# A change to a kernel

A Trainium2 kernel in Tile. Each change is traced through the code before it is run; then its result is given, and at the end why.

## The inputs

From the reference program:

~~~python
D_MODEL = 1024
BATCH = 1
SEQ = 256
DEPTH = 4
N_MIXERS = 3
BLOCK = 128
ROPE_THETA = 10000.0
NORM_EPS = 1e-6
A_HEADS = 8
A_HEAD_DIM = D_MODEL // (2 * A_HEADS)
A_V_DIM = 2 * A_HEAD_DIM
A_IN = 4 * A_HEADS * A_HEAD_DIM + A_HEADS * A_V_DIM
B_HEADS = 16
B_HEAD_DIM = D_MODEL // B_HEADS
B_IN = 3 * B_HEADS * B_HEAD_DIM
C_HEADS = 16
C_KV_HEADS = 2
C_GROUP = C_HEADS // C_KV_HEADS
C_HEAD_DIM = 64
WINDOW = 128
C_IN = (C_HEADS + 2 * C_KV_HEADS) * C_HEAD_DIM
ROPE_DIM = 64
FFN_HIDDEN = -(-8 * D_MODEL // (3 * 256)) * 256
N_A = (DEPTH + 2) // 3
N_B = (DEPTH + 1) // 3
N_C = DEPTH // 3
kernel_name = "hybrid_diff_stickbreak_swasink_trunk"
_drawn_inputs = setup_inputs
def setup_inputs(seed: int = 0) -> dict:
    key = jax.random.key(seed)
    ks = jax.random.split(key, 16)
    f32 = jnp.float32
    def dense(k, shape, fan_in):
        return jax.random.normal(k, shape, f32) * (fan_in ** -0.5)
    x = jax.random.normal(ks[0], (BATCH, SEQ, D_MODEL), f32)
    positions = jnp.broadcast_to(jnp.arange(SEQ, dtype=jnp.int32)[None, :], (BATCH, SEQ))
    norm_gains = 1.0 + 0.02 * jax.random.normal(ks[1], (DEPTH, 4, D_MODEL), f32)
    a_w_in = dense(ks[2], (N_A, D_MODEL, A_IN), D_MODEL)
    a_w_out = dense(ks[3], (N_A, A_HEADS * A_V_DIM, D_MODEL), A_HEADS * A_V_DIM)
    a_lambda = 0.1 * jax.random.normal(ks[4], (N_A, 4, A_HEAD_DIM), f32)
    a_subln = 1.0 + 0.02 * jax.random.normal(ks[5], (N_A, A_V_DIM), f32)
    b_w_in = dense(ks[6], (N_B, D_MODEL, B_IN), D_MODEL)
    b_w_out = dense(ks[7], (N_B, B_HEADS * B_HEAD_DIM, D_MODEL), B_HEADS * B_HEAD_DIM)
    c_w_in = dense(ks[8], (N_C, D_MODEL, C_IN), D_MODEL)
    c_w_out = dense(ks[9], (N_C, C_HEADS * C_HEAD_DIM, D_MODEL), C_HEADS * C_HEAD_DIM)
    c_sinks = 0.5 * jax.random.normal(ks[10], (N_C, C_HEADS), f32)
    ffn_w_gate = dense(ks[11], (DEPTH, D_MODEL, FFN_HIDDEN), D_MODEL)
    ffn_w_up = dense(ks[12], (DEPTH, D_MODEL, FFN_HIDDEN), D_MODEL)
    ffn_w_down = dense(ks[13], (DEPTH, FFN_HIDDEN, D_MODEL), FFN_HIDDEN)
    return {"x": x, "positions": positions, "norm_gains": norm_gains,
            "a_w_in": a_w_in, "a_w_out": a_w_out, "a_lambda": a_lambda, "a_subln": a_subln,
            "b_w_in": b_w_in, "b_w_out": b_w_out,
            "c_w_in": c_w_in, "c_w_out": c_w_out, "c_sinks": c_sinks,
            "ffn_w_gate": ffn_w_gate, "ffn_w_up": ffn_w_up, "ffn_w_down": ffn_w_down}
def setup_inputs(seed=0):
    import zlib
    import numpy as np
    out = dict(_drawn_inputs(seed))
    spreads = {}
    factors = {'c_sinks': 3.939}
    for name, (base, spread) in spreads.items():
        noise = np.random.default_rng([zlib.crc32(name.encode()), seed]).standard_normal(out[name].shape)
        drawn = base * np.exp(spread * noise) if base else spread * noise
        out[name] = __import__('jax').numpy.asarray(drawn.astype(out[name].dtype))
    for name, factor in factors.items():
        out[name] = (out[name] * factor).astype(out[name].dtype)
    return out
~~~

## The kernel

This version passes the check below.

~~~python
import math
from contextlib import ExitStack
import concourse.bass as bass
import concourse.tile as tile
from concourse import mybir
from concourse._compat import with_exitstack
from concourse.masks import make_identity
F32 = mybir.dt.float32
F32R = mybir.dt.float32r
BF16 = mybir.dt.bfloat16
I32 = mybir.dt.int32
U16 = mybir.dt.uint16
AF = mybir.ActivationFunctionType
ALU = mybir.AluOpType
AX = mybir.AxisListType
PSUM = bass.MemoryType.PSUM
P = 128
D = 1024
KT = D // P
DEPTH = 4
EPS = 1e-6
HIDDEN = 2816
NCH = HIDDEN // 256
NEG = -1.0e30
SCALE = 0.125
THETA = 10000.0
RING = 11
STAGE = 4
AHEAD = 3
LAG = 8
TMP = 8
STEPS = 4
WARM = 30
BANKS = {"tp": 1, "mm": 1, "acc": 2}
COLUMN_NS = 1.0 / 2.4
class Emitter:
    def __init__(self, load_dma, split, n_units, edges):
        self.t = 0.0
        self.load_dma, self.split, self.n, self.edges = load_dma, split, n_units, edges
        self.issued = self.loaded = 0
        self.pos = [0, 0]
        self.ring = {}
        self.events = set()
        self.limit = 0
        self.tasks = []
    def spawn(self, gen):
        self.tasks.append([self.t, gen, None])
    def set(self, key):
        self.events.add(key)
    def fetch(self, n):
        while self.issued < min(n, self.n):
            self.load_dma(self.issued)
            self.issued += 1
    def advance(self):
        free = self.pos[1] + RING
        while self.loaded < min((self.pos[0] + AHEAD if self.pos[0] else 2), free, self.limit):
            self.fetch(self.loaded + STAGE)
            self.ring[self.loaded] = self.split(self.loaded)
            self.loaded += 1
    def run_task(self, task):
        while True:
            try:
                what = task[1].send(None)
            except StopIteration:
                return False
            if what[0] == "d":
                task[0] = self.t + what[1]
                return True
            if what[0] == "e" and what[1] not in self.events:
                task[2] = what[1]
                return True
    def run_main(self, m):
        s = m["s"]
        value = None
        if m["want"] == "w":
            u = self.pos[s]
            value = self.ring[u]
            self.pos[s] += 1
            if s == 1:
                self.ring.pop(u)
            m["want"] = None
        try:
            what = m["gen"].send(value)
        except StopIteration:
            m["done"] = True
            return
        if what[0] == "d":
            m["ready"] = self.t + what[1]
            m["want"] = None
        elif what[0] == "e":
            m["want"] = what[1]
        else:
            m["want"] = "w"
    def can(self, m):
        if m["done"]:
            return False
        if m["want"] is None:
            return True
        if m["want"] == "w":
            s = m["s"]
            lag = self.pos[0] - self.pos[1]
            return self.pos[s] in self.ring and (lag < LAG if s == 0 else lag > 0)
        return m["want"] in self.events
    def run(self, gens):
        mains = [dict(s=s, gen=g, ready=0.0, want=None, done=False) for s, g in enumerate(gens)]
        while True:
            self.advance()
            ran = False
            for task in list(self.tasks):
                if task[2] is not None and task[2] in self.events:
                    task[2] = None
                if task[2] is None and task[0] <= self.t:
                    if not self.run_task(task):
                        self.tasks.remove(task)
                    ran = True
                    break
            if ran:
                continue
            behind = any(self.pos[1] < w <= self.pos[0] for w in self.edges)
            order = mains[::-1] if behind else mains
            if self.pos[1] == 0:
                order = sorted(order, key=lambda m: m["want"] is not None)
            for m in order:
                if self.can(m) and m["ready"] <= self.t:
                    self.run_main(m)
                    ran = True
                    break
            if ran:
                continue
            times = [x[0] for x in self.tasks if x[2] is None] + [m["ready"] for m in mains if self.can(m)]
            if not times:
                assert all(m["done"] for m in mains) and not self.tasks, "the emission is stuck"
                return
            self.t = max(self.t, min(times))
@with_exitstack
def trunk_kernel(ctx, tc, x, positions, norm_gains, a_w_in, a_w_out, a_lambda, a_subln, b_w_in, b_w_out,
                 c_w_in, c_w_out, c_sinks, w_gate, w_up, w_down, out, depth=DEPTH):
    nc = tc.nc
    cst = ctx.enter_context(tc.tile_pool(name="cst", bufs=1))
    ringp = ctx.enter_context(tc.tile_pool(name="ringp", bufs=RING))
    stagep = ctx.enter_context(tc.tile_pool(name="stagep", bufs=STAGE))
    wk = ctx.enter_context(tc.tile_pool(name="wk", bufs=2))
    sm = ctx.enter_context(tc.tile_pool(name="sm", bufs=2))
    ps = ctx.enter_context(tc.tile_pool(name="ps", bufs=1, space=PSUM))
    def bank(tag, s, shape, name):
        return ps.tile(shape, F32, tag=f"{tag}{s}", name=name, bufs=BANKS[tag])
    class Start:
        def __init__(self, engine):
            self.engine, self.on = engine, True
        def __getattr__(self, op):
            call = getattr(self.engine, op)
            def run(*args, **kw):
                i = call(*args, **kw)
                return tc.keep_in_program_order(i) if self.on else i
            return run
    act, dve, pool, pe = (Start(e) for e in (nc.scalar, nc.vector, nc.gpsimd, nc.tensor))
    units, edges = [], []
    def cols_unit(w, kt0, n_kt, c0, n):
        units.append([(0, n_kt * n, w[kt0 * P:(kt0 + n_kt) * P, c0:c0 + n].rearrange("(k p) n -> p k n", p=P), n_kt, n)])
    def chunk512(w, c0):
        for u in range(4):
            cols_unit(w, 2 * u, 2, c0, 512)
    def chunk256(w, c0):
        for u in range(2):
            cols_unit(w, 4 * u, 4, c0, 256)
    def rows_unit(w, kt):
        units.append([(0, 1024, w[kt * P:(kt + 1) * P, :].rearrange("(k p) n -> p k n", p=P), 1, 1024)])
    def gate_up(i, c):
        for u in range(4):
            rows = slice(2 * u * P, (2 * u + 2) * P)
            cols = slice(256 * c, 256 * c + 256)
            units.append([
                (j * 256, 512, w[i, rows, cols].rearrange("(k p) n -> p k n", p=P), 2, 256)
                for j, w in enumerate((w_gate, w_up))])
    def downs(c):
        return range(c - 1, c) if 0 < c < NCH - 2 else range(NCH - 3, NCH) if c == NCH - 1 else ()
    for i in range(depth):
        kind, inst = i % 3, i // 3
        if kind in (0, 1):
            w_in, w_out = (a_w_in[inst], a_w_out[inst]) if kind == 0 else (b_w_in[inst], b_w_out[inst])
            for g in range(2):
                for part in range(3):
                    chunk512(w_in, part * 1024 + 512 * g)
        else:
            w_in, w_out = c_w_in[inst], c_w_out[inst]
            chunk256(w_in, 1024)
            for g in range(4):
                chunk256(w_in, 256 * g)
        edges.append(len(units))
        for kt in range(KT):
            rows_unit(w_out, kt)
        for c in range(NCH):
            gate_up(i, c)
            for d in downs(c):
                for j in range(2):
                    rows_unit(w_down[i], 2 * d + j)
        edges.append(len(units))
    staged = {}
    def load_dma(u):
        t = stagep.tile([P, 1024], F32, tag="stage", name=f"stage_{u}")
        parts = units[u]
        if len(parts) == 1:
            _, _, src, n_kt, n = parts[0]
            nc.sync.dma_start(t.rearrange("p (k n) -> p k n", n=n), src)
        else:
            tv = t.rearrange("p (k g n) -> p k g n", g=2, n=256)
            for j, (_, _, src, _, _) in enumerate(parts):
                nc.sync.dma_start(tv[:, :, j, :], src)
        staged[u] = t
    def split(u):
        t = staged.pop(u)
        hi = ringp.tile([P, 1024], F32R, tag="hi", name=f"hi_{u}")
        lo = ringp.tile([P, 1024], F32R, tag="lo", name=f"lo_{u}")
        act.activation(hi, t, AF.Copy)
        dve.tensor_tensor(lo, t, hi.bitcast(F32), ALU.subtract)
        return hi, lo
    em = Emitter(load_dma, split, len(units), edges)
    zero = wk.tile([P, P], BF16, tag="t2k", name="zero", bufs=TMP)
    dve.memset(zero, 0.0)
    warm = bank("acc", 0, [P, P], "warm")
    for _ in range(WARM):
        nc.tensor.matmul(warm, zero, zero, start=True, stop=True)
    pos_i = sm.tile([P, 2], I32, name="pos_i", bufs=1)
    nc.scalar.dma_start(pos_i, positions.rearrange("b (s p) -> p (b s)", p=P))
    rows = wk.tile([P, P], F32, tag="t2k", name="rows", bufs=TMP)
    nc.scalar.dma_start(rows, norm_gains.rearrange("l n (k p) -> (l n k) p", p=P))
    xs = [cst.tile([P, D], F32, name=f"x_{s}") for s in range(2)]
    for h in range(2):
        nc.sync.dma_start(xs[0][:, 512 * h:512 * h + 512], x[0, 0:P, 512 * h:512 * h + 512])
    em.fetch(2)
    nc.sync.dma_start(xs[1], x[0, P:2 * P, :])
    subr = wk.tile([2, P], F32, tag="t2k", name="subr", bufs=TMP)
    lam_in = wk.tile([P, 2, 2, 2, 64], F32, tag="t2k", name="lam_in", bufs=TMP)
    nsink = sm.tile([P, 16], F32, name="nsink", bufs=1)
    nc.scalar.dma_start(subr, a_subln)
    nc.scalar.dma_start(lam_in, a_lambda.rearrange("i (a b) d -> (i a b d)", b=2).partition_broadcast(P))
    nc.scalar.dma_start(nsink, c_sinks[0].partition_broadcast(P))
    inv = sm.tile([P, 32], F32, name="inv", bufs=1)
    mhalf = sm.tile([P, 8], F32, name="mhalf", bufs=1)
    quarter = sm.tile([P, 1], F32, name="quarter", bufs=1)
    pool.memset(quarter, math.pi / 2)
    act.activation(sm.tile([P, 1], F32, tag="preload", name="preload", bufs=1), quarter, AF.Sin)
    for j in range(32):
        pool.memset(inv[:, j:j + 1], THETA ** (-2.0 * j / 64))
    pool.memset(mhalf, -0.5)
    ident = cst.tile([P, P], F32, name="ident")
    make_identity(nc, ident)
    identb = cst.tile([P, P], BF16, name="identb")
    pool.tensor_copy(identb, ident)
    masks = {n: cst.tile([P, P], BF16, name=f"mask_{n}") for n in ("causal", "strict", "before")}
    for n, op, sign in (("causal", ALU.is_ge, 1), ("strict", ALU.is_gt, 1), ("before", ALU.is_gt, -1)):
        m = masks[n]
        pool.memset(m, 0.0)
        pool.affine_select(out=m, in_=m, compare_op=op, fill=NEG, base=0, pattern=[[-sign, P]], channel_multiplier=sign)
    reset = cst.tile([P, 256], F32, name="reset")
    pool.memset(reset, 0.0)
    pool.memset(reset[:, 255:256], 1.0)
    tpg = bank("acc", 1, [P, P], "tp_gain")
    nc.tensor.transpose(tpg, rows, ident)
    gains = cst.tile([P, P], F32, name="gains")
    gsub = sm.tile([P, 2], F32, name="gsub", bufs=1)
    lam_init = [0.8 - 0.6 * math.exp(-0.3 * i) for i in (0, 3)]
    nlam = sm.tile([P, 2], F32, name="nlam", bufs=1)
    cosf = cst.tile([P, 2, 64], F32, name="cosf")
    sinf = cst.tile([P, 2, 64], F32, name="sinf")
    def tables():
        magic = 12582912.0
        posf = sm.tile([P, 2], F32, name="posf", bufs=1)
        r, k, kh, kl, c = (wk.tile([P, 64], F32, tag="t2k", name=f"rt_{n}", bufs=TMP) for n in ("r", "k", "kh", "kl", "c"))
        dve.tensor_copy(posf, pos_i)
        for s in range(2):
            dve.tensor_scalar(r[:, 32 * s:32 * s + 32], inv, posf[:, s:s + 1], None, ALU.mult)
        dve.tensor_scalar(k, r, 1.0 / (2 * math.pi), magic, ALU.mult, ALU.add)
        dve.tensor_scalar(k, k, -magic, None, ALU.add)
        dve.tensor_scalar(kh, k, 1.0 / 2048, magic, ALU.mult, ALU.add)
        dve.tensor_scalar(kh, kh, -magic, 2048.0, ALU.add, ALU.mult)
        yield
        dve.tensor_tensor(kl, k, kh, ALU.subtract)
        yield
        p0 = math.floor(2 * math.pi * 2.0 ** 9) / 2.0 ** 9
        p1 = math.floor((2 * math.pi - p0) * 2.0 ** 21) / 2.0 ** 21
        p2 = 2 * math.pi - p0 - p1
        for kk, pc in ((kh, p0), (kl, p0), (kh, p1), (kl, p1), (k, p2)):
            dve.scalar_tensor_tensor(r, kk, -pc, r, ALU.mult, ALU.add)
            yield
        lim = 3.1415925
        dve.tensor_scalar(r, r, lim, -lim, ALU.min, ALU.max)
        yield
        act.activation(c, r, AF.Abs)
        rv = r.rearrange("p (s n) -> p s n", s=2)
        cv = c.rearrange("p (s n) -> p s n", s=2)
        for h in range(2):
            act.activation(cosf[:, :, 32 * h:32 * h + 32], cv, AF.Sin, bias=quarter, scale=-1.0)
        act.activation(sinf[:, :, 0:32], rv, AF.Sin, scale=-1.0)
        act.activation(sinf[:, :, 32:64], rv, AF.Sin)
    def scalars():
        lsum = sm.tile([P, 4], F32, tag="lsum", name="lsum", bufs=1)
        lprod = wk.tile([P, 4, 64], F32, tag="t2k", name="lprod", bufs=TMP)
        lv = lam_in.rearrange("p i a b d -> p (i a) b d")
        pool.tensor_tensor(lprod, lv[:, :, 0, :], lv[:, :, 1, :], ALU.mult)
        dve.tensor_reduce(lsum, lprod, AX.X, ALU.add)
        act.activation(lsum, lsum, AF.Exp)
        for j in range(2):
            pool.tensor_scalar(nlam[:, j:j + 1], lsum[:, 2 * j + 1:2 * j + 2], lsum[:, 2 * j:2 * j + 1], -lam_init[j],
                                    ALU.subtract, ALU.add)
        pool.tensor_scalar(nsink, nsink, -1.0, None, ALU.mult)
        tps = bank("acc", 1, [P, 2], "tp_sub")
        nc.tensor.transpose(tps, subr, ident[:2, :2])
        for j in range(2):
            dve.tensor_scalar(gsub[:, j:j + 1], tps[:, j:j + 1], 1.0 - lam_init[j], None, ALU.mult)
    rope_tables = tables()
    next(rope_tables)
    dve.tensor_copy(gains, tpg)
    for _ in range(3):
        next(rope_tables)
    def mm(o, a, b, start, stop, f32=False):
        pe.matmul(o, a, b, start=start, stop=stop)
        n = 1
        for d in o.shape[1:]:
            n *= d
        em.t += n * COLUMN_NS * (4 if f32 else 1)
    def mm3(o, ah, al, bh, bl, first, last):
        mm(o, ah, bh, first, False)
        mm(o, ah, bl, False, False)
        mm(o, al, bh, False, last)
    def transpose(o, i):
        pe.transpose(o, i, ident)
        em.t += P * COLUMN_NS * 4
    def rstd_of(name, s, ss, more=EPS, extra=None):
        u = sm.tile([P, 1], F32, tag=f"u{s}", name=f"u_{name}")
        r = sm.tile([P, 1], F32, tag=f"r{s}", name=f"r_{name}", bufs=3)
        pool.tensor_scalar(u, ss, more, extra, ALU.add, *([ALU.add] if extra else []))
        pool.tensor_tensor(r, u, mhalf[:, 0:1], ALU.pow)
        return r
    def first_halves(s, tps, gs, th, tl, name):
        ys = []
        for half in range(2):
            y = wk.tile([P, 4, P], F32, tag="t2k", name=f"y_{name}_{half}", bufs=TMP)
            dve.tensor_tensor(y, tps[half], gs[half].unsqueeze(2).to_broadcast([P, 4, P]), ALU.mult)
            ys.append(y)
            if s == 0:
                next(rope_tables)
        for half in range(2):
            hs = slice(4 * half, 4 * half + 4)
            act.activation(th[:, hs, :], ys[half], AF.Copy)
            dve.tensor_tensor(tl[:, hs, :], ys[half], th[:, hs, :].bitcast(F32), ALU.subtract)
            if s == 0:
                for _ in rope_tables if half else range(2):
                    next(rope_tables, None)
                em.limit = half + 1
                em.advance()
        em.limit = len(units)
    def pre_norm(s, n, name):
        ss = sm.tile([P, 1], F32, tag=f"ss{s}", name=f"ss_{name}")
        th = wk.tile([P, KT, P], F32R, tag=f"xh{s}", name=f"xh_{name}", bufs=1)
        tl = wk.tile([P, KT, P], F32R, tag=f"xl{s}", name=f"xl_{name}", bufs=1)
        tps, gs = [], []
        for half in range(2):
            tp = bank(("tp", "mm")[half], s, [P, 4, P], f"tp_{name}_{half}")
            for j in range(4):
                kt = 4 * half + j
                transpose(tp[:, j, :], xs[s][:, kt * P:(kt + 1) * P])
            tps.append(tp)
            gs.append(gains[:, n * KT + 4 * half:n * KT + 4 * half + 4])
        if act.on:
            first_halves(s, tps, gs, th, tl, name)
        else:
            for half in range(2):
                for j in range(4):
                    act.activation(th[:, 4 * half + j, :], tps[half][:, j, :], AF.Copy, scale=gs[half][:, j:j + 1])
                for j in range(4):
                    kt = 4 * half + j
                    dve.scalar_tensor_tensor(tl[:, kt, :], tps[half][:, j, :], gs[half][:, j:j + 1], th[:, kt, :].bitcast(F32),
                                             ALU.mult, ALU.subtract)
        junk = wk.tile([P, D], BF16, tag="junk", name=f"junk_{name}", bufs=1)
        act.activation(junk, xs[s], AF.Square, scale=1.0 / 32, accum_out=ss)
        return th, tl, rstd_of(name, s, ss)
    def load_gain(i, n):
        t = wk.tile([P, D], F32, tag="gain", name=f"gain_{i}_{n}")
        nc.sync.dma_start(t, norm_gains[i, n].partition_broadcast(P))
        return t
    gain_tiles = {}
    def gain_of(i, n):
        if (i, n) not in gain_tiles:
            gain_tiles[i, n] = load_gain(i, n)
        return gain_tiles[i, n]
    def post_norm(s, acc, gain, name):
        ss = sm.tile([P, 2], F32, tag=f"ssp{s}", name=f"ssp_{name}")
        junk = wk.tile([P, D], BF16, tag="junk", name=f"junk_{name}", bufs=1)
        mg = [wk.tile([P, 512], F32, tag="t2k", name=f"mg_{name}{h}", bufs=TMP) for h in range(2)]
        for h in range(2):
            act.activation(junk[:, h * 512:(h + 1) * 512], acc[h], AF.Square, scale=1.0 / 32, accum_out=ss[:, h:h + 1])
        r = rstd_of(name, s, ss[:, 0:1], ss[:, 1:2], EPS)
        for h in range(2):
            dve.tensor_tensor(mg[h], acc[h], gain[:, h * 512:(h + 1) * 512], ALU.mult)
        for h in range(2):
            cs = slice(h * 512, (h + 1) * 512)
            dve.scalar_tensor_tensor(xs[s][:, cs], mg[h], r, xs[s][:, cs], ALU.mult, ALU.add)
    def rows_product(acc, ah, al, w, first, last):
        cols = [slice(h * 512, (h + 1) * 512) for h in range(2)]
        if last:
            for h, cs in enumerate(cols):
                mm3(acc[h], ah, al, w[0][:, cs], w[1][:, cs], first, last)
        else:
            for v in range(2):
                for h, cs in enumerate(cols):
                    mm(acc[h], ah, w[v][:, cs], first and v == 0, False)
            for h, cs in enumerate(cols):
                mm(acc[h], al, w[0][:, cs], False, False)
    def out_proj(s, oT, name, last):
        acc = None
        for kt in range(KT):
            yield ("e", (name, "o", kt))
            w = yield ("w",)
            if acc is None:
                yield ("e", (name, "s", last))
                acc = [bank("acc", s, [P, 512], f"acc_{name}_{h}") for h in range(2)]
            oh, ol = (t[:, kt % 4, :] for t in oT[kt // 4])
            rows_product(acc, oh, ol, w, kt == 0, kt == KT - 1)
        return acc
    def project(s, xn, n, units_, name, first, tag="mm"):
        b = bank("acc" if first else tag, s, [P, n], f"mm_{name}")
        per = KT // units_
        for u in range(units_):
            w = yield ("w",)
            js = [(per * u + j, slice(j * n, (j + 1) * n)) for j in range(per)]
            for kt, cs in js:
                for v in range(2):
                    mm(b, xn[0][:, kt, :], w[v][:, cs], kt == 0 and v == 0, False)
            for kt, cs in js:
                mm(b, xn[1][:, kt, :], w[0][:, cs], False, kt == KT - 1)
        return b
    def rope(b, n, cr, sr, name, outs=None):
        t1 = wk.tile([P, n, 64], F32, tag="t2k", name=f"t1_{name}", bufs=TMP)
        t2 = wk.tile([P, n, 64], F32, tag="t2k", name=f"t2_{name}", bufs=TMP)
        bv = b.rearrange("p (h d) -> p h d", d=64)
        dve.tensor_tensor(t1, bv, cr.unsqueeze(1).to_broadcast([P, n, 64]), ALU.mult)
        b4 = b.rearrange("p (h a d) -> p h a d", a=2, d=32)[:, :, ::-1, :]
        s4 = sr.rearrange("p (a d) -> p a d", a=2).unsqueeze(1).to_broadcast([P, n, 2, 32])
        dve.tensor_tensor(t2.rearrange("p h (a d) -> p h a d", a=2), b4, s4, ALU.mult)
        for o in (outs or [t1]):
            dve.tensor_tensor(o, t1, t2, ALU.add)
        return t1
    def scaled_tables(s, r, name):
        tabs = {}
        for which in "kq":
            tabs[which] = [wk.tile([P, 64], F32, tag=f"{n}{which}{s}", name=f"{n}{which}_{name}", bufs=1) for n in ("cr", "sr")]
            for t, f in zip(tabs[which], (cosf, sinf)):
                if which == "k":
                    dve.tensor_scalar(t, f[:, s, :], r, None, ALU.mult)
                else:
                    dve.tensor_scalar(t, f[:, s, :], r, SCALE, ALU.mult, ALU.mult)
        return tabs
    def four_transposes(s, src, dst, name):
        tp = bank("tp", s, [P, 4, P], name)
        for j in range(4):
            transpose(tp[:, j, :], src[:, j * P:(j + 1) * P])
        act.activation(dst, tp, AF.Copy)
    kT, V = {}, {}
    def queries(s, n, name):
        return wk.tile([P, n, P], F32, tag=f"qT{s}", name=f"qT_{name}", bufs=1)
    def score_banks(s, n, name):
        return [bank("acc", s, [P, 2, n], f"sc_{name}{j}") for j in range(2)]
    def score_products(s, sc, q, k, mask):
        for p in range(2):
            for kb in range(s + 1):
                for j in range(2):
                    hs = slice(64 * j, 64 * j + 64)
                    mm(sc[j][:, p, kb * P:(kb + 1) * P], q(p)[hs], k(p, kb)[hs], p == 0 and kb == 0, False, True)
        for j in range(2):
            kbs = [kb for kb in range(s + 1) if mask(kb) is not None]
            for kb in kbs:
                mm(sc[j][:, :, kb * P:(kb + 1) * P], identb, mask(kb).unsqueeze(1).to_broadcast([P, 2, P]), False, kb == kbs[-1])
    def by_dma(src, n, name):
        planes = wk.tile([P, 2, n * P], U16, tag="t2k", name=f"hp_{name}", bufs=TMP)
        pool.tensor_copy(planes, src.bitcast(U16).rearrange("p (n w) -> p w n", w=2))
        turned = wk.tile([P, 2, n, P], U16, tag="t2k", name=f"hq_{name}", bufs=TMP)
        nc.sync.dma_start_transpose(turned.rearrange("p w b t -> p (w b) t"), planes.rearrange("p w n -> p (w n)"))
        return turned
    def words(dst, turned):
        pool.tensor_copy(dst.bitcast(U16).rearrange("p b (t w) -> p w b t", w=2), turned)
    def two_groups(s, name):
        return [[wk.tile([P, 4, P], F32R, tag=f"o{p}{s}", name=f"o{p}_{name}{g}") for p in "hl"] for g in range(2)]
    def split_rows(oT, sl, src, scale=None):
        hi, lo = oT[0][:, sl, :], oT[1][:, sl, :]
        if scale is None:
            act.activation(hi, src, AF.Copy)
            dve.tensor_tensor(lo, src, hi.bitcast(F32), ALU.subtract)
        else:
            act.activation(hi, src, AF.Copy, scale=scale)
            dve.scalar_tensor_tensor(lo, src, scale, hi.bitcast(F32), ALU.mult, ALU.subtract)
    def layer_a(s, i, xn):
        inst = i // 3
        name = f"a{i}{s}"
        nk = s + 1
        tabs = scaled_tables(s, xn[2], name)
        oT = two_groups(s, name)
        wT, st, qT = {}, {}, {}
        def turned(chunk, g, which):
            t = rope(chunk, 8, *tabs[which], f"{name}{g}{which}")
            yield ("d", 2000)
            dst = None
            if which == "k":
                dst = kT[g, s] = wk.tile([P, 4, P], F32, tag=f"kT{g}{s}", name=f"kT_{name}{g}", bufs=1)
            else:
                dst = qT[g] = queries(s, 4, f"{name}{g}")
            four_transposes(s, t.rearrange("p h d -> p (h d)"), dst, f"tt_{name}{g}{which}")
            em.set((name, which, g))
            if which == "k":
                yield from scores(g)
        def scores(g):
            yield ("e", (name, "q", g))
            if s:
                yield ("e", (f"a{i}0", "k", g))
            yield ("d", 700)
            wT[g] = wk.tile([P, 4, nk, P], F32, tag=f"wT{s}", name=f"wT_{name}{g}", bufs=1)
            l = st[g] = sm.tile([P, 2, 4], F32, tag=f"l{s}", name=f"l_{name}{g}", bufs=2)
            el = st[g, "el"] = sm.tile([P, 4], F32, tag=f"el{s}", name=f"el_{name}{g}", bufs=2)
            ws = {}
            for step in range(3):
                if step < 2:
                    h0 = 2 * step
                    hs = slice(h0, h0 + 2)
                    sc = score_banks(s, nk * P, f"{name}{g}{h0}")
                    score_products(s, sc, lambda p: qT[g][:, h0 + p, :], lambda p, kb: kT[g, kb][:, h0 + p, :],
                                   lambda kb: masks["causal"] if kb == s else None)
                    nm = sm.tile([P, 2, 2], F32, tag=f"nm{s}", name=f"nm_{name}{g}{h0}")
                    e = [wk.tile([P, 2, nk * P], F32, tag="t2k", name=f"e{c}_{name}{g}{h0}", bufs=TMP) for c in range(2)]
                    if step:
                        em.set((name, "s", g))
                    for c in range(2):
                        dve.tensor_reduce(nm[:, c, :], sc[c], AX.X, ALU.max, negate=True)
                    for c in range(2):
                        for h in range(2):
                            act.activation(e[c][:, h, :], sc[c][:, h, :], AF.Exp, bias=nm[:, c, h:h + 1],
                                                 accum_out=l[:, c, h0 + h:h0 + h + 1])
                    r = sm.tile([P, 2], F32, tag=f"rl{s}", name=f"rl_{name}{g}{h0}")
                    dve.reciprocal(r, l[:, 1, hs])
                    dve.scalar_tensor_tensor(r, r, nlam[:, inst:inst + 1], l[:, 0, hs], ALU.mult, ALU.mult)
                    w = ws[step] = wk.tile([P, 2, nk * P], F32, tag=f"as{s}", name=f"w_{name}{g}{h0}", bufs=STEPS)
                    for h in range(2):
                        dve.scalar_tensor_tensor(w[:, h, :], e[1][:, h, :], r[:, h:h + 1], e[0][:, h, :], ALU.mult, ALU.add)
                    yield ("d", 3500)
                if step > 0:
                    if step == 2:
                        yield ("d", 1500)
                    tp = bank("tp", s, [P, 2, nk, P], f"tw_{name}{g}{step}")
                    for h in range(2):
                        for kb in range(nk):
                            transpose(tp[:, h, kb, :], ws[step - 1][:, h, kb * P:(kb + 1) * P])
                    act.activation(wT[g][:, 2 * step - 2:2 * step], tp, AF.Copy)
                    yield ("d", 300)
            lv = l[:, 0, :]
            dve.scalar_tensor_tensor(el, lv, EPS, lv, ALU.mult, ALU.mult)
            em.set((name, "w", g))
        def values(g):
            yield ("e", (name, "w", g))
            if s:
                yield ("e", (f"a{i}0", "v", g))
            yield ("d", 500)
            o = bank("tp", s, [P, 4, P], f"pv_{name}{g}")
            for h in range(4):
                for kb in range(nk):
                    mm(o[:, h, :], wT[g][:, h, kb, :], V[g, kb][:, h * P:(h + 1) * P], kb == 0, kb == nk - 1, True)
            ss = sm.tile([P, 4], F32, tag=f"os{s}", name=f"os_{name}{g}")
            junk = wk.tile([P, D], BF16, tag="junk", name=f"junk_{name}{g}", bufs=1)
            for h in range(4):
                act.activation(junk[:, h * P:(h + 1) * P], o[:, h, :], AF.Square, accum_out=ss[:, h:h + 1])
            dve.scalar_tensor_tensor(ss, ss, 1.0 / P, st[g, "el"], ALU.mult, ALU.add)
            pool.tensor_tensor(ss, ss, mhalf[:, 0:4], ALU.pow)
            on = wk.tile([P, 4, P], F32, tag="t2k", name=f"on_{name}{g}", bufs=TMP)
            dve.tensor_tensor(on, o, ss.unsqueeze(2).to_broadcast([P, 4, P]), ALU.mult)
            yield ("d", 4200)
            tp = bank("tp", s, [P, 4, P], f"to_{name}{g}")
            for h in range(4):
                transpose(tp[:, h, :], on[:, h, :])
            split_rows(oT[g], slice(0, 4), tp, gsub[:, inst:inst + 1])
            yield ("d", 900)
            for h in range(4):
                em.set((name, "o", 4 * g + h))
        for g in range(2):
            for which in "qkv":
                chunk = yield from project(s, xn, 512, 4, f"{name}{g}{which}", g == 0 and which == "q")
                if which == "v":
                    V[g, s] = wk.tile([P, 512], F32, tag=f"V{g}{s}", name=f"V_{name}{g}", bufs=1)
                    act.activation(V[g, s], chunk, AF.Copy, scale=xn[2])
                    em.set((name, "v", g))
                    em.spawn(values(g))
                    yield ("d", 600)
                else:
                    em.spawn(turned(chunk, g, which))
                    yield ("d", 1500)
        return oT, name
    def layer_b(s, i, xn):
        name = f"b{i}{s}"
        nk = s + 1
        n = nk * P
        oT = two_groups(s, name)
        aT, qT = {}, {}
        def turned(chunk, g, which):
            t = wk.tile([P, 512], F32, tag="t2k", name=f"t_{name}{g}{which}", bufs=TMP)
            act.activation(t, chunk, AF.Copy, scale=xn[2])
            yield ("d", 900)
            dst = None
            if which == "k":
                dst = kT[g, s] = wk.tile([P, 4, P], F32, tag=f"kT{g}{s}", name=f"kT_{name}{g}", bufs=1)
            else:
                dst = qT[g] = queries(s, 4, f"{name}{g}")
            four_transposes(s, t, dst, f"tt_{name}{g}{which}")
            em.set((name, which, g))
            if which == "k":
                yield from scores(g)
        def scores(g):
            yield ("e", (name, "q", g))
            if s:
                yield ("e", (f"b{i}0", "k", g))
            yield ("d", 700)
            aT[g] = wk.tile([P, 4, 2, nk, P], F32, tag=f"wT{s}", name=f"aT_{name}{g}", bufs=1)
            as_ = {}
            for step in range(3):
                if step < 2:
                    p0 = 2 * step
                    sc = score_banks(s, n, f"{name}{g}{p0}")
                    score_products(s, sc, lambda p: qT[g][:, p0 + p, :], lambda p, kb: kT[g, kb][:, p0 + p, :],
                                   lambda kb: masks["strict"] if kb == s else None)
                    b, f, sm = [], [], []
                    for j in range(2):
                        f.append(wk.tile([P, 2, n], F32, tag="t2k", name=f"f{j}_{name}{g}{p0}", bufs=TMP))
                        sm.append(wk.tile([P, 2, n], F32, tag="t2k", name=f"s{j}_{name}{g}{p0}", bufs=TMP))
                        b.append(wk.tile([P, 2, n], F32, tag=f"as{s}", name=f"b{j}_{name}{g}{p0}", bufs=STEPS))
                        pool.memset(f[j][:, :, n - 1:n], 0.0)
                    for j in range(2):
                        act.activation(f[j][:, :, 0:n - 1], sc[j][:, :, 1:n], AF.Sigmoid, scale=-SCALE)
                        act.activation(b[j], sc[j], AF.Sigmoid, scale=SCALE)
                    for j in range(2):
                        for p in (1, 0):
                            dve.tensor_tensor_scan(sm[j][:, p, ::-1], f[j][:, p, ::-1],
                                                         reset[:, 256 - n:256][:, ::-1], 0.0, ALU.mult, ALU.max)
                        dve.tensor_tensor(b[j], b[j], sm[j], ALU.mult)
                    as_[step] = b
                    if step:
                        em.set((name, "s", g))
                    yield ("d", 3500)
                if step > 0:
                    if step == 2:
                        yield ("d", 1500)
                    for p in range(2):
                        tp = bank("tp", s, [P, 2, nk, P], f"ta_{name}{g}{2 * step - 2 + p}")
                        for j in range(2):
                            for kb in range(nk):
                                transpose(tp[:, j, kb, :], as_[step - 1][j][:, p, kb * P:(kb + 1) * P])
                        act.activation(aT[g][:, 2 * step - 2 + p], tp, AF.Copy)
                        yield ("d", 300)
            em.set((name, "w", g))
        def values(g):
            yield ("e", (name, "w", g))
            if s:
                yield ("e", (f"b{i}0", "v", g))
            yield ("d", 500)
            o = bank("tp", s, [P, 4, P], f"pv_{name}{g}")
            for p in range(4):
                for j in range(2):
                    for kb in range(nk):
                        mm(o[64 * j:64 * j + 64, p, :], V[g, kb][:, p * P + 64 * j:p * P + 64 * j + 64], aT[g][:, p, j, kb, :],
                           kb == 0, kb == nk - 1, True)
            split_rows(oT[g], slice(0, 4), o)
            yield ("d", 900)
            for h in range(4):
                em.set((name, "o", 4 * g + h))
        for g in range(2):
            for which in "qkv":
                chunk = yield from project(s, xn, 512, 4, f"{name}{g}{which}", g == 0 and which == "q")
                if which == "v":
                    V[g, s] = wk.tile([P, 512], F32, tag=f"V{g}{s}", name=f"V_{name}{g}", bufs=1)
                    act.activation(V[g, s], chunk, AF.Copy, scale=xn[2])
                    em.set((name, "v", g))
                    em.spawn(values(g))
                    yield ("d", 600)
                else:
                    em.spawn(turned(chunk, g, which))
                    yield ("d", 600)
        return oT, name
    def layer_c(s, i, xn):
        name = f"c{i}{s}"
        nk = s + 1
        n = nk * P
        tabs = scaled_tables(s, xn[2], name)
        oT = two_groups(s, name)
        def keys(chunk):
            kd = wk.tile([P, 2, 2, 64], F32, tag="t2k", name=f"kd_{name}", bufs=TMP)
            rope(chunk[:, 0:P], 2, *tabs["k"], f"{name}k", [kd[:, :, 0, :], kd[:, :, 1, :]])
            V["c", s] = wk.tile([P, P], F32, tag=f"V0{s}", name=f"V_{name}", bufs=1)
            act.activation(V["c", s], chunk[:, P:2 * P], AF.Copy, scale=xn[2])
            yield ("d", 1200)
            tp = bank("tp", s, [P, 2, P], f"tk_{name}")
            for c in range(2):
                transpose(tp[:, c, :], kd[:, c].rearrange("p a d -> p (a d)"))
            t = kT["c", s] = wk.tile([P, 2, P], F32, tag=f"kT0{s}", name=f"kT_{name}", bufs=1)
            act.activation(t, tp, AF.Copy)
            em.set((name, "k"))
        def heads(chunk, g):
            t = rope(chunk, 4, *tabs["q"], f"{name}{g}q")
            yield ("d", 1300)
            tp = bank("tp", s, [P, 2, P], f"tq_{name}{g}")
            for p in range(2):
                transpose(tp[:, p, :], t.rearrange("p h d -> p (h d)")[:, p * P:(p + 1) * P])
            qT = queries(s, 2, f"{name}{g}")
            act.activation(qT, tp, AF.Copy)
            yield ("e", (name, "k"))
            if s:
                yield ("e", (f"c{i}0", "k"))
            yield ("d", 700)
            kv = g // 2
            pT = wk.tile([P, 2, 2, nk, P], F32, tag=f"wT{s}", name=f"pT_{name}{g}", bufs=1)
            sc = score_banks(s, n, f"{name}{g}")
            score_products(s, sc, lambda p: qT[:, p, :], lambda p, kb: kT["c", kb][:, kv, :],
                           lambda kb: masks["causal" if kb == s else "before"])
            em.set((name, "s", g))
            nm = sm.tile([P, 2, 2], F32, tag=f"nm{s}", name=f"nm_{name}{g}")
            es = sm.tile([P, 2, 2], F32, tag=f"es{s}", name=f"es_{name}{g}")
            l = sm.tile([P, 2, 2], F32, tag=f"l{s}", name=f"l_{name}{g}")
            sink = nsink[:, 4 * g:4 * g + 4].rearrange("p (b j) -> p j b", j=2)
            for j in range(2):
                dve.tensor_reduce(nm[:, j, :], sc[j], AX.X, ALU.max, negate=True)
            dve.tensor_tensor(nm, nm, sink, ALU.min)
            dve.tensor_tensor(es, nm, sink, ALU.subtract)
            e = [wk.tile([P, 2, n], F32, tag=f"as{s}", name=f"e{j}_{name}{g}", bufs=STEPS) for j in range(2)]
            for j in range(2):
                for p in range(2):
                    act.activation(e[j][:, p, :], sc[j][:, p, :], AF.Exp, bias=nm[:, j, p:p + 1],
                                         accum_out=l[:, j, p:p + 1])
            act.activation(es, es, AF.Exp)
            dve.tensor_tensor(l, l, es, ALU.add)
            dve.reciprocal(l, l)
            for j in range(2):
                dve.tensor_tensor(e[j], e[j], l[:, j, :].unsqueeze(2).to_broadcast([P, 2, n]), ALU.mult)
            yield ("d", 6000)
            for p in range(2):
                tp = bank("tp", s, [P, 2, nk, P], f"tpr_{name}{g}{p}")
                for j in range(2):
                    for kb in range(nk):
                        transpose(tp[:, j, kb, :], e[j][:, p, kb * P:(kb + 1) * P])
                act.activation(pT[:, p], tp, AF.Copy)
                yield ("d", 500)
            o = bank("tp", s, [P, 2, P], f"pv_{name}{g}")
            for p in range(2):
                for j in range(2):
                    for kb in range(nk):
                        mm(o[64 * j:64 * j + 64, p, :], V["c", kb][:, 64 * kv:64 * kv + 64], pT[:, p, j, kb, :],
                           kb == 0, kb == nk - 1, True)
            split_rows(oT[g // 2], slice(2 * (g % 2), 2 * (g % 2) + 2), o)
            yield ("d", 600)
            for h in range(2):
                em.set((name, "o", 2 * g + h))
        for part in range(5):
            chunk = yield from project(s, xn, 256, 2, f"{name}{part}", part == 0)
            if part == 0:
                em.spawn(keys(chunk))
            else:
                em.spawn(heads(chunk, part - 1))
            yield ("d", 2000)
        return oT, name
    def ffn(s, i, xn):
        name = f"f{i}{s}"
        half = sm.tile([P, 1], F32, tag=f"half{s}", name=f"half_{name}", bufs=1)
        hsq = sm.tile([P, 1], F32, tag=f"hsq{s}", name=f"hsq_{name}", bufs=1)
        dve.tensor_scalar(half, xn[2], 0.5, None, ALU.mult)
        dve.tensor_tensor(hsq, half, xn[2], ALU.mult)
        acc = None
        hT = {}
        def down(c):
            nonlocal acc
            yield ("e", (name, "h", c))
            for j in range(2):
                w = yield ("w",)
                if acc is None:
                    acc = [bank("acc", s, [P, 512], f"acc_{name}_{q}") for q in range(2)]
                j2 = 2 * (c % 2) + j
                rows_product(acc, hT[c][0][:, j2, :], hT[c][1][:, j2, :], w, c == 0 and j == 0, c == NCH - 1 and j == 1)
            del hT[c]
        def turn(c, h):
            yield ("d", 2600)
            turned = by_dma(h, 2, f"{name}{c}")
            yield ("d", 4200)
            if c % 2 == 0:
                hT[c] = hT[c + 1] = [wk.tile([P, 4, P], F32R, tag=f"o{q}{s}", name=f"hT{q}_{name}{c}") for q in "hl"]
            t = wk.tile([P, 2, P], F32, tag="t2k", name=f"hx_{name}{c}", bufs=TMP)
            words(t, turned)
            split_rows(hT[c], slice(2 * (c % 2), 2 * (c % 2) + 2), t)
            em.set((name, "h", c))
        for c in range(NCH):
            chunk = yield from project(s, xn, 512, 4, f"{name}{c}", c == 0, ("tp", "mm")[c % 2])
            t = wk.tile([P, 256], F32, tag=f"as{s}", name=f"t_{name}{c}", bufs=STEPS)
            h = wk.tile([P, 256], F32, tag=f"as{s}", name=f"h_{name}{c}", bufs=STEPS)
            act.activation(t, chunk[:, 0:256], AF.Tanh, scale=half)
            dve.scalar_tensor_tensor(t, t, 1.0, chunk[:, 0:256], ALU.add, ALU.mult)
            dve.scalar_tensor_tensor(h, t, hsq, chunk[:, 256:512], ALU.mult, ALU.mult)
            if c < NCH - 1:
                em.spawn(turn(c, h))
            for d in downs(c):
                if d < NCH - 1:
                    yield from down(d)
        tp = bank("mm", s, [P, 2, P], f"th_{name}")
        for j in range(2):
            transpose(tp[:, j, :], h[:, j * P:(j + 1) * P])
        hT[c] = [wk.tile([P, 4, P], F32R, tag=f"o{q}{s}", name=f"hT{q}_{name}{c}") for q in "hl"]
        split_rows(hT[c], slice(2 * (c % 2), 2 * (c % 2) + 2), tp)
        em.set((name, "h", c))
        yield ("d", 700)
        yield from down(NCH - 1)
        return acc
    def stream(s):
        if s:
            yield ("d", 1500)
        for i in range(depth):
            kind = i % 3
            xn = pre_norm(s, 4 * i, f"n{i}{s}")
            yield ("d", 600)
            if i == 0 and s:
                scalars()
                act.on = dve.on = pool.on = pe.on = False
            gain = gain_of(i, 1)
            oT, name = yield from (layer_a, layer_b, layer_c)[kind](s, i, xn)
            acc = yield from out_proj(s, oT, name, (1, 1, 3)[kind])
            post_norm(s, acc, gain, f"m{i}{s}")
            yield ("d", 4000)
            gain = gain_of(i, 3)
            xn = pre_norm(s, 4 * i + 2, f"q{i}{s}")
            yield ("d", 600)
            acc = yield from ffn(s, i, xn)
            post_norm(s, acc, gain, f"e{i}{s}")
            if i < depth - 1:
                yield ("d", 4000)
        for h in range(2):
            cs = slice(h * 512, (h + 1) * 512)
            nc.sync.dma_start(out[0, s * P:(s + 1) * P, cs], xs[s][:, cs])
    em.run([stream(0), stream(1)])
_INS = ["x", "positions", "norm_gains", "a_w_in", "a_w_out", "a_lambda", "a_subln", "b_w_in", "b_w_out", "c_w_in",
        "c_w_out", "c_sinks", "ffn_w_gate", "ffn_w_up", "ffn_w_down"]
_OUTS = [((1, 256, 1024), "float32")]
def kernel(**inputs):
    import numpy as _np
    import concourse.bacc as _bacc
    from concourse.bass_utils import run_bass_kernel_spmd as _run
    nc = _bacc.Bacc("TRN2", target_bir_lowering=False, num_devices=1, dynamic_dma_scratch_size=1024)
    arrays, args = {}, []
    for name in _INS:
        a = _np.ascontiguousarray(inputs[name])
        arrays[f"in_{name}_dram"] = a
        args.append(nc.dram_tensor(f"in_{name}_dram", a.shape, mybir.dt.from_np(a.dtype), kind="ExternalInput").ap())
    for j, (shape, dtype) in enumerate(_OUTS):
        dt = mybir.dt.from_np(_np.dtype(dtype))
        args.append(nc.dram_tensor(f"out_{j}_dram", shape, dt, kind="ExternalOutput").ap())
    with tile.TileContext(nc) as tc:
        trunk_kernel(tc, *args)
    r = _run(nc, [arrays], core_ids=[0])
    return r.results[0]["out_0_dram"]
~~~

## The check

Each version is built for the chip and then run in the instruction-level simulator with its race detector on. The run must end, and the outputs must be finite and agree with the reference within bounds. A version can fail by a data race, a semaphore race, a deadlock, NaN or inf, wrong values, a read of memory that it has not written, or a refusal by the build. The simulator fills memory that was never written with NaN and refuses most reads of bytes that still belong to an earlier tile. Tile gives a tile its slot at its first write; tiles of one tag take their slots in the order in which the code first writes them, while other ready work may be reordered; a deadlock over slots is found when the kernel is built.

## Change 1, to the kernel above

~~~diff
--- before.py
+++ after.py
@@ -184,8 +184,8 @@
         else:
             w_in, w_out = c_w_in[inst], c_w_out[inst]
             chunk256(w_in, 1024)
-            for g in range(4):
-                chunk256(w_in, 256 * g)
+            for g in range(2):
+                chunk512(w_in, 512 * g)
         edges.append(len(units))
         for kt in range(KT):
             rows_unit(w_out, kt)
@@ -698,22 +698,26 @@
             t = kT["c", s] = wk.tile([P, 2, P], F32, tag=f"kT0{s}", name=f"kT_{name}", bufs=1)
             act.activation(t, tp, AF.Copy)
             em.set((name, "k"))
-        def heads(chunk, g):
-            t = rope(chunk, 4, *tabs["q"], f"{name}{g}q")
-            yield ("d", 1300)
-            tp = bank("tp", s, [P, 2, P], f"tq_{name}{g}")
-            for p in range(2):
-                transpose(tp[:, p, :], t.rearrange("p h d -> p (h d)")[:, p * P:(p + 1) * P])
-            qT = queries(s, 2, f"{name}{g}")
-            act.activation(qT, tp, AF.Copy)
+        def heads(chunk, kv):
+            t = rope(chunk, 8, *tabs["q"], f"{name}{kv}q")
+            yield ("d", 2000)
+            qT = queries(s, 4, f"{name}{kv}")
+            four_transposes(s, t.rearrange("p h d -> p (h d)"), qT, f"tq_{name}{kv}")
             yield ("e", (name, "k"))
             if s:
                 yield ("e", (f"c{i}0", "k"))
             yield ("d", 700)
-            kv = g // 2
-            pT = wk.tile([P, 2, 2, nk, P], F32, tag=f"wT{s}", name=f"pT_{name}{g}", bufs=1)
+            e = weights(qT, kv, 2 * kv)
+            yield ("d", 3500)
+            e2 = weights(qT, kv, 2 * kv + 1)
+            yield ("d", 2500)
+            yield from values(e, kv, 2 * kv)
+            yield ("d", 1500)
+            yield from values(e2, kv, 2 * kv + 1)
+        def weights(qT, kv, g):
             sc = score_banks(s, n, f"{name}{g}")
-            score_products(s, sc, lambda p: qT[:, p, :], lambda p, kb: kT["c", kb][:, kv, :],
+            q0 = 2 * (g % 2)
+            score_products(s, sc, lambda p: qT[:, q0 + p, :], lambda p, kb: kT["c", kb][:, kv, :],
                            lambda kb: masks["causal" if kb == s else "before"])
             em.set((name, "s", g))
             nm = sm.tile([P, 2, 2], F32, tag=f"nm{s}", name=f"nm_{name}{g}")
@@ -734,7 +738,9 @@
             dve.reciprocal(l, l)
             for j in range(2):
                 dve.tensor_tensor(e[j], e[j], l[:, j, :].unsqueeze(2).to_broadcast([P, 2, n]), ALU.mult)
-            yield ("d", 6000)
+            return e
+        def values(e, kv, g):
+            pT = wk.tile([P, 2, 2, nk, P], F32, tag=f"wT{s}", name=f"pT_{name}{g}", bufs=1)
             for p in range(2):
                 tp = bank("tp", s, [P, 2, nk, P], f"tpr_{name}{g}{p}")
                 for j in range(2):
@@ -752,8 +758,9 @@
             yield ("d", 600)
             for h in range(2):
                 em.set((name, "o", 2 * g + h))
-        for part in range(5):
-            chunk = yield from project(s, xn, 256, 2, f"{name}{part}", part == 0)
+        for part in range(3):
+            n_cols = 512 if part else 256
+            chunk = yield from project(s, xn, n_cols, n_cols // 128, f"{name}{part}", part == 0)
             if part == 0:
                 em.spawn(keys(chunk))
             else:
~~~

### Trace

1. Hunks in order.
   - Unit list, kind 2: four `chunk256(w_in, 256 * g)` become two `chunk512(w_in, 512 * g)`. This touches the ring units and the stage shapes.
   - `heads(chunk, kv)`: rope over 8 heads, `queries(s, 4)`, `four_transposes`, then two `weights` calls and two `values` generators. Tags, among others: t2k, qT, tp, acc, as, wT.
   - `weights`: `q0 = 2 * (g % 2)` selects the pair; it now returns `e` with no yield inside.
   - `values`: pT is allocated here, then transposes and pv as before.
   - Project loop: three parts, 256 then 512 then 512 columns.

2. Units. Part 0 takes 256//128 = 2 units, `per` = 4, slices of 256, matching `chunk256` (4 k-tiles of 256). Parts 1 and 2 take 4 units, `per` = 2, slices of 512, matching `chunk512`. Total is 2+4+4 = 10, as it was 2·5, so `edges` and stream positions agree. Columns 0..511 and 512..1023 are Q; 1024..1279 stay K and V. The product is [P,512] fp32, 2048 bytes, one bank exactly.

3. Head mapping. Chunk kv holds heads 8kv..8kv+7. Transpose j covers heads 8kv+2j and 8kv+2j+1. For g = 2kv+1, q0 = 2 and p = 0,1 give pairs 2 and 3, which are heads 8kv+4..8kv+7 = 4g..4g+3. `sink` reads 4g..4g+4 as head 2p+j, and `oT[g // 2]` at slice 2(g%2) receives them. The K head is kv. Every pairing closes, g = 0 and g = 3 included.

4. Names and writers. `weights` binds `qT`, `kv` and `g` as parameters, and its lambdas run inside the call. `n` remains nk·128 because the loop uses `n_cols`. `e` is complete (Exp, then the multiply by `l`) before `return e`. `qT` is filled whole: 4 blocks through `act.activation(dst, tp, AF.Copy)`. Both pT halves are written by p = 0,1 before pv reads them.

5. Space. qT at [P,4,P], t1/t2 at 2 KiB, and as at up to 2 KiB for s = 1 match the sizes that layers a and b already give these tags. No tag grows.

6. as slots. Two groups of two tiles fill STEPS = 4. The tiles of g = 2 need those of g = 0 released, which takes the g = 0 transposes through tp. Can tp be stuck behind g = 2? The tp tile of kv = 1's transposes waits on the single qT slot, held by the scores of g = 0 and 1. Those need acc and as slots but no tp, so they proceed. The chain has no cycle.

7. acc. `out_proj` asks for acc only after event ("s", 3), set right after the last score products of g = 3. `sc` for g = 3 is drained by Exp into the slots of g = 1, released by values(g=1), which uses no acc. It closes.

8. pT has one slot and tp one bank per stream. If group 2's first tp tile were emitted between group 1's and `pv` of group 1, then the copy into pT(g2) would wait on pv(g1), and pv(g1) on the tp bank holding that copy's source: a deadlock. Do the two tasks overlap that way? Inside one task values(g) runs to its end before the next, so only g = 1 against g = 2 matters.

9. Emission clock, stream 0. One unit costs 1280 ns; a pair of transposes 427; scores about 1067; pv 853. Take kv0 spawned at 21.7 µs after a layer-start origin. Stream 0's 2000 delay, four units and tasks put kv1's spawn near 31.7. Scores of g = 1 come at 31.7, values of g = 0 from 35.3, and values of g = 1 from 41.7. pv(g1) ends near 45.2. Scores of g = 3 end near 46.3, and group 2 cannot open before 46.3 + 2.5 = 48.8. Separated by about 3.5 µs.

10. Stream 1 has doubled work (scores 2134, tpr 853, pv 1707). kv0 spawns near 41.5. After `pos[0]` reaches the edge, stream 1 goes first, but stream 0's tasks interleave, so kv1 spawns near 57.4. values(g=0) opens near 59.1 and values(g=1) near 70.6, with its second transposes near 73. Scores of g = 3 end near 75.7. kv0 stands earlier in `self.tasks`, so pv(g1) follows at once and ends near 77.4. Group 2 opens at 78.2. The gap is under 1 µs on a hand estimate, but `yield ("d", 2500)` keeps the order: group 2 opens 2.5 µs after g = 3, and pv(g1) is already due.

11. A correction to the comfort of step 10: with the other stream absent, a rough tally puts group 2's first transposes just ahead of pv(g1). The order therefore depends on the interference of the other stream's units, which the estimate includes but not exactly.

12. mm bank. Part 2's product needs the chunk of part 1 released; its only readers are the two rope multiplies, emitted at spawn, as tasks run before mains. t2k has 8 slots; one rope holds t1 until its transposes and needs no later t2k tile. No cycle.

13. Rings. Stream 0's heads wait only on their own keys, so stream 1 cannot hold them. `out_proj` of stream 0 may take one unit and then wait for ("s", 3), within LAG 8 and RING 11. Emission proceeds.

14. Weighing. Indices, shapes, units and initialisation all close. The single live risk is the g = 1 / g = 2 overlap on tp and pT, a deadlock at build; the estimated order avoids it in both streams. The riskiest new access is the first write of pT(g2), held behind pv(g1) by the 2500 delay after the second `weights`. Forecast: it should pass, with a deadlock as the main alternative.

Verdict before the run: it passes the check (chance of passing: 69 in 100).

### Result

The version deadlocked.

~~~text
DeadlockException: Deadlock detected!
Tile gain_3_1_8553 (needed by I-8554, InstDMACopy from kernel.py::380) is waiting for a slot of tag 'gain' of pool 'wk' (bufs=2); all of that tag's slots are held by gain_2_1_5933, gain_2_3_6804.
Tile pv_c211_6672 (needed by I-6673, InstMatmult from kernel.py::153) is waiting for a slot of tag 'tp1' of pool 'ps' (bufs=1); all of that tag's slots are held by tpr_c2120_6666.
Tile pT_c212_6665 (needed by I-6671, InstActivation from kernel.py::153) is waiting for a slot of tag 'wT1' of pool 'wk' (bufs=1); all of that tag's slots are held by pT_c211_6639.
Tile hi_219_6886 (needed by I-6888, InstActivation from kernel.py::153) is waiting for a slot of tag 'hi' of pool 'ringp' (bufs=11); all of that tag's slots are held by hi_208_6216, hi_209_6332, hi_210_6590, hi_211_6603, hi_212_6655, hi_213_6698, hi_214_6722, hi_215_6735, hi_216_6762, hi_217_6861, hi_218_6874.
Tile stage_223_6908 (needed by I-6909, InstDMACopy from kernel.py::204) is waiting for a slot of tag 'stage' of pool 'stagep' (bufs=4); all of that tag's slots are held by stage_219_6759, stage_220_6858, stage_221_6871, stage_222_6884.
If the tiles on a line above must be live at the same time, raise bufs= for their tag or give some of them another tag.
  line 861, in kernel: with tile.TileContext(nc) as tc:
~~~

## Trying a fix

Step 8 named this cycle: `tpr_c2120` holds `tp1` while its copy waits for `pT_c212`; `pT_c211` keeps `wT1` until `pv_c211`, which needs `tp1`. Step 10's clock failed to keep group 2 behind `pv_c211`; the repair must supply an event that orders them.

~~~diff
--- before.py
+++ after.py
@@ -712,4 +712,6 @@
             e2 = weights(qT, kv, 2 * kv + 1)
             yield ("d", 2500)
+            if kv:
+                yield ("e", (name, "o", 3))
             yield from values(e, kv, 2 * kv)
             yield ("d", 1500)
~~~

Group 1 sets ("o", 3) only after `pv` and `split_rows`, so group 2's transposes can no longer come between in either stream. The first heads task never waits for the second, so the emission cannot stick there. Both `weights` calls stay ahead of the wait, leaving ("s", 3) where it was. No tile is added or enlarged. The remaining risk is a second cycle through `as`, `t2k` or the shared ring that the first one hid, which looks small. Chance of passing: 88 in 100.

The patched version passed the check.

The run confirms that no deadlock is left, though the patched version was not run on a chip. The patch cures the fault by an event. An event is not the only repair, although the try says that one must be supplied: a second slot for the `wT` tag would let the copy into `pT_c212` go on and free `tp1`, if SBUF has the room. The event asks for slightly more than the order needs: `("o", 3)` is set after `split_rows` and `yield ("d", 600)`, when the pv products alone would do. In `layer_a` and `layer_b`, too, no event but only the emission clock keeps the transposes of `scores(1)` behind the pv of `values(0)`, which share `wT` and `tp`.

## Why change 1 failed

By the check's rule, tiles of one tag are first written in the order in which the code writes them. Groups 1 and 2 belong to different `heads` tasks, so that order was set by the emission clock. In the original kernel every group ran one `heads` sequence with `yield ("d", 6000)` before its transposes; equal delays and spaced spawns kept the order, and no event did.

On a chip. The build stops while the instructions are being ordered, so no program exists and nothing reaches a chip.

The trace in hindsight. Step 8 wrote down the exact cycle; step 10 closed it wrongly. It said "`yield ("d", 2500)` keeps the order", but that line delays only the task that runs it, here kv 1, from the time it is reached. It does not wait for group 1's pv in the kv 0 task.

Step 10 also leaned on kv 0 standing earlier in `self.tasks`. The test `task[0] <= self.t` skips a task still in its delay, and each `yield ("d", 500)` in `values` opens such a gap after the transposes. Kv 1 can run there.

The hand-estimated margin was 0.8 µs (77.4 against 78.2), on a clock that the other stream's work also moves. Step 11 admitted that the order was not settled, yet step 14 repeated the 2500 delay as the protection. That no `("e", ...)` ordered the two tasks was visible before the run; the patched version adds one.

To carry over. When tasks share tags, and one task can hold a tile of one tag while it waits for a slot of another, trace the order in which their first writes are emitted. An event fixes that order; a delay leaves it to the clock, which may or may not give a safe one. A cycle found on paper is not closed by a sub-microsecond clock estimate.
